# A change to a kernel

A Trainium2 kernel in raw Bass. Each change is traced through the code before it is run; then its result is given, and at the end why.

## The inputs

From the reference program:

~~~python
D_MODEL = 1024
BATCH = 1
SEQ = 256
DEPTH = 1
DEC_BATCH = 8
DEC_SEQ = 1
PAST_LEN = 2048
PAGE_SIZE = 128
CONV_DIM = D_MODEL
CONV_W = 3
HEAD_DIM = 64
N_HEADS = D_MODEL // HEAD_DIM
N_KV = max(N_HEADS // 8, 1)
GROUP = N_HEADS // N_KV
WINDOW = 128
ATTN_BLOCK = 128
ATTN_SCALE = HEAD_DIM ** -0.5
N_BUCKETS = 32
MAX_DISTANCE = 128
NEG_INF = -1e30
N_EXPERTS = 32
TOP_K = 4
D_EXPERT = D_MODEL
SWIGLU_ALPHA = 1.702
SWIGLU_LIMIT = 7.0
MOE_BLOCK = 128
EPS = 1e-5
IN_SPLITS = (CONV_DIM, CONV_DIM, CONV_DIM, N_HEADS * HEAD_DIM, N_KV * HEAD_DIM, N_KV * HEAD_DIM, D_MODEL, D_MODEL)
IN_DIM = sum(IN_SPLITS)
kernel_name = 'hybrid_shortconv_swa_moe_step'
_drawn_inputs = setup_inputs
def setup_inputs(seed: int = 0) -> dict:
    key = jax.random.key(seed)
    ks = jax.random.split(key, 24)
    def nrm(k, shape, s):
        return jax.random.normal(k, shape, jnp.float32) * s
    win_buf = min(WINDOW, PAST_LEN)
    return {
        'x_prompt': nrm(ks[0], (BATCH, SEQ, D_MODEL), 1.0),
        'x_sample': nrm(ks[1], (DEC_BATCH, DEC_SEQ, D_MODEL), 1.0),
        'state_conv': nrm(ks[2], (DEPTH, DEC_BATCH, CONV_W - 1, CONV_DIM), 1.0),
        'cache_k_win': nrm(ks[3], (DEPTH, DEC_BATCH, win_buf, N_KV, HEAD_DIM), 1.0),
        'cache_v_win': nrm(ks[4], (DEPTH, DEC_BATCH, win_buf, N_KV, HEAD_DIM), 1.0),
        'rel_bias': nrm(ks[5], (N_BUCKETS, N_HEADS), 0.5),
        'attn_norm_w': 1.0 + nrm(ks[6], (DEPTH, D_MODEL), 0.01),
        'w_in': nrm(ks[7], (DEPTH, D_MODEL, IN_DIM), D_MODEL ** -0.5),
        'conv_w': nrm(ks[8], (DEPTH, CONV_W, CONV_DIM), CONV_W ** -0.5),
        'q_norm_w': 1.0 + nrm(ks[9], (DEPTH, HEAD_DIM), 0.01),
        'k_norm_w': 1.0 + nrm(ks[10], (DEPTH, HEAD_DIM), 0.01),
        'sinks': nrm(ks[11], (DEPTH, N_HEADS), 0.5),
        'w_out': nrm(ks[12], (DEPTH, D_MODEL, D_MODEL), D_MODEL ** -0.5),
        'ffn_norm_w': 1.0 + nrm(ks[13], (DEPTH, D_MODEL), 0.01),
        'w_router': nrm(ks[14], (DEPTH, D_MODEL, N_EXPERTS), D_MODEL ** -0.5),
        'b_router': nrm(ks[15], (DEPTH, N_EXPERTS), 0.01),
        'w_up': nrm(ks[16], (DEPTH, N_EXPERTS, D_MODEL, 2 * D_EXPERT), D_MODEL ** -0.5),
        'b_up': nrm(ks[17], (DEPTH, N_EXPERTS, 2 * D_EXPERT), 0.01),
        'w_down': nrm(ks[18], (DEPTH, N_EXPERTS, D_EXPERT, D_MODEL), D_EXPERT ** -0.5),
        'b_down': nrm(ks[19], (DEPTH, N_EXPERTS, D_MODEL), 0.01),
    }
def setup_inputs(seed=0):
    import zlib
    import numpy as np
    out = dict(_drawn_inputs(seed))
    spreads = {}
    factors = {'q_norm_w': 8.0,
     'k_norm_w': 4.485,
     'sinks': 41.36,
     'b_up': 8.0,
     'b_down': 8.0,
     'b_router': 2.928}
    for name, (base, spread) in spreads.items():
        noise = np.random.default_rng([zlib.crc32(name.encode()), seed]).standard_normal(out[name].shape)
        drawn = base * np.exp(spread * noise) if base else spread * noise
        out[name] = __import__('jax').numpy.asarray(drawn.astype(out[name].dtype))
    for name, factor in factors.items():
        out[name] = (out[name] * factor).astype(out[name].dtype)
    return out
~~~

## The kernel

This version passes the check below. Parts that the changes do not touch are left out, as marked.

~~~python
from contextlib import ExitStack
import numpy as np
import concourse.bass as bass
from concourse import mybir
from concourse.alu_op_type import AluOpType as ALU
F32 = mybir.dt.float32
BF16 = mybir.dt.bfloat16
I32 = mybir.dt.int32
ACT = mybir.ActivationFunctionType
AX = mybir.AxisListType
D = 1024
SEQ, DEC = 256, 8
NT = SEQ + DEC
KT = D // 128
HD, NKV, GROUP = 64, 2, 8
NH = NKV * GROUP
WIN = 128
NBUCKET, MAXDIST = 32, 128
NE, TOPK = 32, 4
FF = 1024
EPS = 1e-5
NEG = -1e30
ALPHA, LIMIT = 1.702, 7.0
TOK = [(0, 128), (128, 128), (256, DEC)]
CAP = 64
PASSES = -(-NT // CAP)
PAIRS = NE // 2
SLOTS = 6
SLOT = 4096
W_IN_CHUNKS, W_OUT_CHUNKS = 13, 2
FIRST_CHUNKS = W_IN_CHUNKS + W_OUT_CHUNKS
UP_CHUNKS, DOWN_CHUNKS = KT, KT // 2
PAIR_CHUNKS = UP_CHUNKS + DOWN_CHUNKS
EXTRA = {4: 0, 5: 1, 8: 2}
FIRST_PAIR = {}
# ... lines 36 to 38 left out
LOOP_CHUNK = FIRST_CHUNKS - len(EXTRA)
XIN, BG, CG, QC, KC_, VC_, GC, GA = 0, 1024, 2048, 3072, 4096, 4224, 4352, 5376
C_ID, C_BLK, C_TRI, C_ONE, C_IOTA, C_BUCKET, C_SEL, C_HEAD, C_N = 0, 128, 256, 384, 512, 577, 705, 737, 865
V_ANORM, V_FNORM, V_CONV, V_QN, V_KN, V_N = 0, 8, 16, 40, 41, 42
# ... lines 43 to 60 left out
def tile_list():
    tiles = [("k", 0, 0, 0), ("v", 0, 1, 0)]
    groups = [("q", 0), ("q", 1), ("cg", 0), ("xin", 0), ("bg", 0), ("gc", 0),
              ("cg", 1), ("xin", 1), ("bg", 1), ("gc", 1), ("ga", 0), ("ga", 1)]
    for c, (kind, half) in enumerate(groups):
        tiles += [(kind, c + 1, j, 4 * half + j) for j in range(4)]
    return tiles
TILES = tile_list()
CHUNK_COL = {"q": QC, "cg": CG, "xin": XIN, "bg": BG, "gc": GC, "ga": GA}
UNITS = [(0, 0), (1, 0), (0, 4), (1, 4)]
SPLITS = 6
def plan():
    after = {n: [] for n in range(len(TILES))}
# ... lines 74 to 88 left out
    for n, what, part in ((14, "s_scores", 0), (15, "s_scores", 1), (16, "s_bias", 0), (18, "s_norm", 0),
                          (21, "s_turn", 0), (24, "s_values", 0), (31, "s_values", 1)):
# ... lines 91 to 100 left out
STEPS = plan()
COLS_FIRST = next(a for what, a in STEPS if what == "h_cols")
COLS = [(2, 0, 8), (0, 0, 4), (0, 4, 4), (1, 0, 4), (1, 4, 4)]
BRANCH = [("out", (2, 0)), ("out", (0, 0)), ("x_cols", 0), ("rms", 2), ("out", (1, 0)), ("x_cols", 1),
          ("logits", 2), ("out", (0, 1)), ("x_cols", 3), ("rms", 0), ("out", (1, 1)), ("x_cols", 2),
          ("x_cols", 4), ("rms", 1), ("logits", 0), ("logits", 1)]
FILLS_OF = {"tile": 0, "square_in": 0, "split": 0, "qknorm": 0, "scores": 0, "bias": 0, "exp": 0, "norm": 0, "turn": 0, "s_norm": 0, "out": 0, "rms": 0}
FILL, _n = {}, 0
for _s in STEPS + BRANCH + [("route", 0), ("gather", 0), ("gather", 1)]:
    _n += FILLS_OF.get(_s[0], 1)
    FILL[_s] = _n
PRE_FILLS = _n
PAIR_FILLS = 9
OUTPUTS = [(0, 0), (1, 0), (0, 1), (1, 1), (2, 0), (2, 1)]
BY_ACT = ("cg", "gc", "ga")
ACT_TILES = [sum(t[0] in BY_ACT for t in TILES[:n]) for n in range(len(TILES) + 1)]
DVE_TILES = [sum(t[0] not in BY_ACT for t in TILES[:n]) for n in range(len(TILES) + 1)]
XIN_END = [18, 34]
VECS = 6
class Count:
    def __init__(self, sem, base=0):
        self.sem, self.n = sem, base
    def next(self):
        self.n = self.n + 1
        return self.n
def build(nc, x_prompt, x_sample, state_conv, cache_k, cache_v, rel_bias, attn_norm_w, w_in, conv_w, q_norm_w,
          k_norm_w, sinks, w_out, ffn_norm_w, w_router, b_router, w_up, b_up, w_down, b_down, consts,
          y_prompt, y_sample, conv_prompt, k_prompt, v_prompt, conv_sample, k_sample, v_sample):
    with ExitStack() as ctx:
        def sb(name, shape, dt=F32):
            return ctx.enter_context(nc.sbuf_tensor(name, shape, dt))
        def sem(name):
            return ctx.enter_context(nc.semaphore(name))
        ring = sb("ring", [128, SLOTS, SLOT])
        x = sb("x", [128, 3, D])
        hn = sb("hn", [128, 3, D])
        cst = sb("cst", [128, C_N])
        rows = sb("rows", [128, 128])
        cols = sb("cols", [128, V_N])
        rb = sb("rb", [NBUCKET, NH])
        brouter = sb("brouter", [128, NE])
        sink = sb("sink", [128, NKV, GROUP])
        sink_col = sb("sink_col", [NH, 1])
        ssink = sb("ssink", [128, 1])
        conv_row = sb("conv_row", [128, D])
# ... lines 146 to 149 left out
        tmp = sb("tmp", [128, 2, NT])
        rt = sb("rt", [128, NT])
        stat = sb("stat", [128, 64])
        flag = sb("flag", [1, 4], I32)
        AREA = 8 * NT * 4 + KT * (NT + 2) + 2 * NT + 3 * 2048
        area = sb("area", [128, AREA])
        class Area:
            def __init__(self, at):
                self.at = at
            def take(self, n):
                self.at += n
                assert self.at <= AREA
                return area[:, self.at - n:self.at]
# ... lines 163 to 177 left out
        stab = sb("stab", [128, WIN])
# ... lines 179 to 182 left out
        two = Area(2 * KT * NT)
        xsT = two.take(1024).rearrange("p (k s) -> p k s", k=KT)
        extra0 = area[:, two.at:two.at + SLOT]
        act_out = two.take(FF)
        aT = two.take(1024).rearrange("p (k s) -> p k s", k=KT)
        y_pair = two.take(D)
        glu = two.take(FF)
        pick = two.take(3 * 128).rearrange("p (m e s) -> p m e s", m=3, e=2)
        gateT = two.take(NT)
        gpick = two.take(3 * 128).rearrange("p (m e s) -> p m e s", m=3, e=2)
        bias_down = two.take(D // 2).bitcast(BF16)
        assert two.at <= 3 * KT * NT + KT * (NT + 2) + 2 * NT + KT * NT
        two.at = 3 * KT * NT + KT * (NT + 2) + 2 * NT + KT * NT
# ... lines 196 to 200 left out
        NPOS = PASSES * NE + 2
        pos = two.take(3 * NPOS).rearrange("p (m e) -> p m e", m=3)
        sel = two.take(64).bitcast(BF16).rearrange("p (e s) -> p e s", e=2)
        bias_up = two.take(FF).bitcast(BF16)
        extra = [extra0, extra1, area[:, 0:SLOT]]
        lg = sb("lg", [128, 3, NE])
        mask = sb("mask", [128, 3, NE], BF16)
        count_w = sb("count_w", [128, 2, 128], BF16)
        t32 = sb("t32", [128, 3, NE])
# ... lines 210 to 217 left out
        pA = ctx.enter_context(nc.psum_tensor("pA", [128, 2048], F32))
        pB = ctx.enter_context(nc.psum_tensor("pB", [128, 2, 512], F32))
        pM = ctx.enter_context(nc.psum_tensor("pM", [128, 2, 512], F32))
        rev_dram = nc.dram_tensor("rev_scratch", (NH, 3 * WIN), F32, kind="Internal")
# ... lines 222 to 224 left out
        sink_loaded = sem("sink_loaded")
        ring_full = [sem(f"ring_full{s}") for s in range(SLOTS)]
        ring_free = sem("ring_free")
        extra_full = [sem(f"extra_full{n}") for n in range(len(EXTRA))]
        dve_step = sem("dve_step")
        bias_cast = sem("bias_cast")
        bias_left = sem("bias_left")
        misc_full = sem("misc_full")
        misc_free = sem("misc_free")
# ... lines 234 to 246 left out
        hn_ready = sem("hn_ready")
# ... lines 248 to 280 left out
        gpick_ready = sem("gpick_ready")
# ... lines 282 to 287 left out
        aT_ready = sem("aT_ready")
# ... lines 289 to 291 left out
        stored = sem("stored")
# ... lines 293 to 308 left out
        def filled(c):
            return 32 * (c // SLOTS + 1)
        @block.sync
        def _(sp):
            sp.dma_start(x[:, 0, :], x_prompt[0, 0:128, :]).then_inc(x_loaded[0], 16)
            sp.dma_start(x[0:DEC, 2, :], x_sample.rearrange("b t d -> (b t) d")).then_inc(x_loaded[2], 16)
            for row, src in ((V_QN, q_norm_w), (V_KN, k_norm_w)):
                sp.dma_start(rows[row:row + 1, :].rearrange("a (h d) -> a h d", h=2),
                             bass.AP(src.tensor, src.offset, [[0, 1], [0, 2], [1, HD]])).then_inc(vecs_loaded, 16)
            sp.dma_start(rb[:], rel_bias).then_inc(vecs_loaded, 16)
            for c in range(FIRST_CHUNKS):
# ... lines 320 to 328 left out
                for dst, src in parts:
                    sp.dma_start(dst, src).then_inc(ring_full[c % SLOTS], 16)
            up = w_up.rearrange("(i e) (k p) n -> e k i p n", e=2, p=128)
            down = w_down.rearrange("(i e) (k t p) n -> e k i p t n", e=2, t=2, p=128)
            def load(dst, full, j, i):
                for e in range(2):
                    d = dst[:, e * 2048:(e + 1) * 2048]
                    if j < UP_CHUNKS:
                        src = up[e, j, bass.ds(i, 1)].rearrange("a p n -> (a p) n")
                    else:
                        d = d.rearrange("p (t n) -> p t n", t=2)
                        src = down[e, j - UP_CHUNKS, bass.ds(i, 1)].rearrange("a p t n -> (a p) t n")
                    sp.dma_start(d, src).then_inc(full, 16)
            def pair(g, i):
                for j in range(PAIR_CHUNKS):
                    c = LOOP_CHUNK + j
                    sp.wait_ge(ring_free, PAIR_CHUNKS * g + (c - SLOTS + 1))
                    load(ring[:, c % SLOTS, :], ring_full[c % SLOTS], j, i)
            for j in range(PAIR_CHUNKS):
# ... lines 348 to 362 left out
            def store(fills):
                for m in range(2):
                    sp.wait_ge(misc_free, fills - len(OUTPUTS) + OUTPUTS.index((m, 1)) + 1)
                    sp.dma_start(y_prompt[0, 128 * m:128 * m + 128, :], x[:, m, :]).then_inc(final_stored, 16)
                sp.wait_ge(misc_free, fills)
                sp.dma_start(y_sample.rearrange("b t d -> (b t) d"), x[0:DEC, 2, :]).then_inc(final_stored, 16)
            store(PRE_FILLS + PAIR_FILLS * PAIRS)
            over = sp.value_load(flag[0:1, 0:1], min_val=0, max_val=1)
# ... lines 371 to 378 left out
        def _(pool):
            pool.dma_start(conv_row[0:2 * DEC, :],
                           state_conv.rearrange("b j d -> (b j) d")).then_inc(state_loaded, 16)
            pool.dma_start(k_cache, cache_k.rearrange("b s h d -> s b (h d)")).then_inc(k_cache_loaded, 16)
            pool.wait_ge(misc_free, FILL["bias_table", 0])
            pool.dma_start(rev_dram[:, :], rev_sb).then_inc(rev_stored, 16)
            pool.dma_start(w_router_sb[:], w_router.rearrange("(k p) e -> p k e", p=128)).then_inc(wr_loaded, 16)
            pool.dma_start(brouter[:], bass.AP(b_router.tensor, b_router.offset, [[0, 128], [1, NE]])).then_inc(wr_loaded, 16)
            pool.wait_ge(rev_stored, 16)
            def load_table(t0):
                for kv in range(NKV):
                    h0 = kv * GROUP + t0
                    src = bass.AP(rev_dram, h0 * 3 * WIN, [[1, 128], [3 * WIN, 4], [1, 2 * WIN]])
                    pool.dma_start(table[:, 4 * kv:4 * kv + 4, :], src).then_inc(table_loaded, 16)
            load_table(0)
            pool.wait_ge(misc_free, FILL["h_cols", 0])
            pool.dma_start(v_cache, cache_v.rearrange("b s h d -> s b (h d)")).then_inc(v_cache_loaded, 16)
            pool.dma_start(conv_sample[0, :, 0, :], state_conv[:, 1, :]).then_inc(stored, 16)
            pool.dma_start(k_sample[0, :, 0:WIN - 1].rearrange("b s h d -> b (s h d)"),
                           cache_k[:, 1:WIN].rearrange("b s h d -> b (s h d)")).then_inc(stored, 16)
            pool.dma_start(v_sample[0, :, 0:WIN - 1].rearrange("b s h d -> b (s h d)"),
                           cache_v[:, 1:WIN].rearrange("b s h d -> b (s h d)")).then_inc(stored, 16)
            pool.wait_ge(misc_free, FILL["v_rows", 0])
            pool.wait_ge(v_cache_loaded, 16)
            pool.dma_start(v_cache[0:1], v_row[0:DEC, 2, :]).then_inc(vnew_loaded, 16)
            pool.dma_start(v_prompt[0, 0].rearrange("s h d -> s (h d)"), v_last[:]).then_inc(v_last_stored, 16)
            pool.dma_start(v_sample[0, :, WIN - 1].rearrange("b h d -> b (h d)"), v_row[0:DEC, 2, :]).then_inc(stored, 16)
            pool.wait_ge(misc_free, FILL["k_rows", 0])
            pool.dma_start(k_prompt[0, 0].rearrange("s h d -> s (h d)"), k_row[:, 0, :]).then_inc(stored, 16)
            pool.dma_start(k_sample[0, :, WIN - 1].rearrange("b h d -> b (h d)"), k_row[0:DEC, 1, :]).then_inc(stored, 16)
            pool.wait_ge(prob_biased, 2)
            load_table(4)
            pool.wait_ge(misc_free, FILL["conv_rows", 1])
            pool.dma_start(conv_prompt[0, 0], conv_row[0:2, :]).then_inc(stored, 16)
            pool.dma_start(conv_sample[0, :, 1, :], conv_row[2:2 + DEC, :]).then_inc(stored, 16)
            pool.wait_ge(misc_free, FILL["values", 3])
            for src, raw, loaded in ((b_up, raw_up, bias_loaded[0]), (b_down, raw_down, bias_loaded[1])):
                for j in range(3):
                    pool.dma_start(raw[32 * j:32 * j + 32], src).then_inc(loaded, 16)
            pool.wait_ge(stored, 16 * 8)
# ... lines 419 to 524 left out
            def pair(g, i):
                for h in range(2):
                    f = slice(512 * h, 512 * h + 512)
                    act.wait_ge(glu_ready, 2 * g + (h + 1))
                    nc.scalar.activation(sig[:, f], glu[:, f], ACT.Sigmoid, scale=ALPHA).then_inc(sig_ready, 1)
                for h in range(2):
                    act.wait_ge(aT_full, 2 * g + (h + 1))
                    nc.scalar.activation(aT[:, 4 * h:4 * h + 4, :].rearrange("p k s -> p (k s)"),
                                         pA[:, 1024 * h:1024 * h + 512], ACT.Copy).then_inc(aT_ready, 1)
                act.wait_ge(down_done, 2 * g + 1)
                nc.scalar.activation(y_pair[:, 0:512], pB[:, 0, :], ACT.Copy).then_inc(y_ready, 1)
# ... lines 536 to 544 left out
        def _(dve):
            V = nc.vector
            step = Count(dve_step)
            def link(ins):
                ins.then_inc(dve_step, 1)
                dve.wait_ge(dve_step, step.next())
            misc = Count(misc_full)
            def misc_bank():
                n = misc.next()
                dve.wait_ge(misc_full, n)
                return pM[:, (n - 1) % 2, :]
# ... lines 556 to 576 left out
            def columns(n, scale):
                m, k0, nk = COLS[n]
                t0, r = TOK[m]
                src = misc_bank()[:, 0:nk * r].rearrange("p (k n) -> p k n", k=nk)
                dst = hT[:, k0:k0 + nk, t0:t0 + r]
                if scale is None:
                    return V.tensor_copy(dst, src)
                return V.tensor_tensor(dst, src, cols[:, scale + k0:scale + k0 + nk].unsqueeze(2)
                                       .to_broadcast([128, nk, r]), ALU.mult)
# ... lines 586 to 756 left out
            for what, a in BRANCH:
# ... lines 758 to 787 left out
                elif what == "logits":
# ... lines 789 to 804 left out
                    link(V.scalar_tensor_tensor(out=e, in0=rank[rows_, :], scalar=stat[rows_, 56 + a:57 + a],
                                                in1=e, op0=ALU.is_le, op1=ALU.mult))
                    V.tensor_tensor(c, c, e, ALU.add).then_inc(mask_ready, 1)
                    V.tensor_scalar(stat[rows_, 52 + a:53 + a], top8[rows_, a, 0:1], -1.0, None,
                                    ALU.mult).then_inc(ex_in, 1)
            b = misc_bank()
            V.scalar_tensor_tensor(out=t32[:, 0:2, :].rearrange("p m e -> p (m e)"), in0=b[:, 0:2 * NE], scalar=1.0,
                                   in1=mask[:, 0:2, :].rearrange("p m e -> p (m e)"), op0=ALU.add, op1=ALU.mult)
            link(V.scalar_tensor_tensor(out=t32[0:DEC, 2, :], in0=b[0:DEC, 2 * NE:3 * NE], scalar=1.0,
                                        in1=mask[0:DEC, 2, :], op0=ALU.add, op1=ALU.mult))
            def picks(place, first):
                iota = cst[:, C_IOTA + first:C_IOTA + first + CAP].unsqueeze(1).unsqueeze(1)
                return V.tensor_tensor(pick, iota.to_broadcast([128, 3, 2, CAP]),
                                       place.unsqueeze(3).to_broadcast([128, 3, 2, CAP]), ALU.is_equal)
            picks(t32[:, :, 0:2], 1).then_inc(pick_ready, 1)
            V.memset(pos[:, :, PASSES * NE:], -1.0)
            V.tensor_scalar(pos[:, :, 0:NE], t32[:], -1.0, None, ALU.add)
# ... lines 822 to 832 left out
            link(V.tensor_reduce(stat[:, 60:61], b[:, 3 * NE:4 * NE], AX.X, ALU.max))
            link(V.tensor_scalar(flag_f32[:], stat[0:1, 60:61], float(CAP), None, ALU.is_gt))
            V.tensor_copy(flag[0:1, 0:1], flag_f32[:]).then_inc(misc_free, 1)
            fw = cols[:, V_FNORM:V_FNORM + KT].unsqueeze(2).to_broadcast([128, KT, 128])
            def gathered(half, b):
                return V.tensor_tensor(xsT[:, 4 * half:4 * half + 4, :], b.rearrange("p (k s) -> p k s", k=4),
                                       fw[:, 4 * half:4 * half + 4, :], ALU.mult)
            for half in range(2):
                gathered(half, misc_bank()).then_inc(misc_free, 1)
            misc0 = misc.n
            assert misc0 == PRE_FILLS, misc0
            step0 = step.n
            LINKS = 4
            def pair(g, i):
                n = 0
                base = step0 + LINKS * g
                def link(ins):
                    nonlocal n
                    n += 1
                    ins.then_inc(dve_step, 1)
                    dve.wait_ge(dve_step, base + n)
                def bank(k):
                    dve.wait_ge(misc_full, PAIR_FILLS * g + (misc0 + k + 1))
                    return pM[:, (misc0 + k) % 2, :]
                V.tensor_copy(sel[0:96], cst[0:96, C_SEL:C_SEL + NE][:, bass.ds(i * 2, 2)].unsqueeze(2)
                              .to_broadcast([96, 2, CAP])).then_inc(sel_ready, 1)
                dve.wait_ge(pick_ready, g + 1)
                V.tensor_tensor(gpick, pick, gate[:, :, bass.ds(i * 2, 2)].unsqueeze(3)
                                .to_broadcast([128, 3, 2, CAP]), ALU.mult).then_inc(gpick_ready, 1)
                dve.wait_ge(gpick_ready, g + 1)
                picks(pos[:, :, bass.ds((g + 1) * 2, 2)], 0).then_inc(pick_ready, 1)
                u = pA[:].rearrange("p (f two) -> p two f", two=2)
                for h in range(2):
                    f = slice(512 * h, 512 * h + 512)
                    dve.wait_ge(up_done, 2 * g + (h + 1))
                    V.tensor_scalar(glu[:, f], u[:, 0, f], LIMIT, None, ALU.min).then_inc(glu_ready, 1)
                    link(V.tensor_scalar(lin[:, f], u[:, 1, f], -LIMIT, LIMIT, ALU.max, ALU.min))
                    dve.wait_ge(glu_ready, 2 * g + (h + 1))
                    link(V.scalar_tensor_tensor(out=lin[:, f], in0=lin[:, f], scalar=1.0, in1=glu[:, f],
                                                op0=ALU.add, op1=ALU.mult))
                    dve.wait_ge(sig_ready, 2 * g + (h + 1))
                    V.tensor_tensor(act_out[:, f], lin[:, f], sig[:, f], ALU.mult).then_inc(a_ready, 1)
                for half in range(2):
                    gathered(half, bank(half)).then_inc(misc_free, 1)
                V.tensor_copy(gateT, bank(2)[:, 0:NT]).then_inc(misc_free, 1)
                dve.wait_ge(down_done, 2 * g + 2)
                V.tensor_copy(y_pair[:, 512:1024], pB[:, 1, :]).then_inc(y_ready_dve, 1)
                for k, (m, h) in enumerate(OUTPUTS):
                    r = TOK[m][1]
                    xs = x[0:r, m, 512 * h:512 * h + 512]
                    V.tensor_tensor(xs, bank(3 + k)[0:r], xs, ALU.add).then_inc(misc_free, 1)
                dve.wait_ge(misc_free, PAIR_FILLS * g + (misc0 + PAIR_FILLS))
                assert n == LINKS
            with dve.Fori(0, PAIRS) as i:
                pair(i, i)
            dve.wait_ge(misc_free, FILL["route", 0])
            over = dve.value_load(flag[0:1, 0:1], min_val=0, max_val=1)
            with dve.If(over > 0):
# ... lines 891 to 895 left out
        def _(pe):
            fills = Count(misc_full)
            def misc_bank():
                if fills.n >= 2:
                    pe.wait_ge(misc_free, fills.n - 1)
                return pM[:, (fills.next() - 1) % 2, :]
            def matmul(out, w, m, start=True, stop=True):
                return pe.matmul(out, w, m, start=start, stop=stop, skip_group_check=True)
            def tr(out, src):
                return pe.transpose(out, src, ident[0:src.shape[0], 0:src.shape[0]])
            def columns(n, src, b):
                m, k0, nk = COLS[n]
                r = TOK[m][1]
                mms = [tr(b[:, r * k:r * k + r], src[0:r, m, 128 * (k0 + k):128 * (k0 + k) + 128]) for k in range(nk)]
                mms[-1].then_inc(misc_full, 1)
                return mms[0]
            def keep_busy(w, m, n):
                for _ in range(n):
                    matmul(pB[:, 0, 0:m.shape[1]], w, m)
# ... lines 915 to 1103 left out
            for m in range(4):
# ... lines 1105 to 1108 left out
                for s in range(min(m, 2) + 1):
                    rs = TOK[s][1]
                    mm = matmul(b[0:out_rows, NE * m:NE * m + NE], count_w[0:rs, int(s != m), 0:out_rows], mask[0:rs, s, :],
                                start=(s == 0), stop=(s == min(m, 2)))
            mm.then_inc(misc_full, 1)
            def gather(bank, half):
                b = bank(half)
                for k in range(4):
                    f = 128 * (4 * half + k)
                    for m, (_, r) in enumerate(TOK):
                        mm = matmul(b[:, 128 * k:128 * k + 128], hn[0:r, m, f:f + 128],
                                    pick[0:r, m].rearrange("p e s -> p (e s)"), start=(m == 0), stop=(m == 2))
                mm.then_inc(misc_full, 1)
            keep_busy(count_w[:, 0, :], count_w[:].rearrange("p a n -> p (a n)"), 12)
            pe.wait_ge(pick_ready, 1)
            pe.wait_ge(hn_ready, 3)
            for half in range(2):
                gather(lambda _: misc_bank(), half)
# ... lines 1127 to 1129 left out
            def pair(g, i, first=False):
                def bank(k):
                    pe.wait_ge(misc_free, PAIR_FILLS * g + (misc0 + k - 1))
                    return pM[:, (misc0 + k) % 2, :]
                def chunk(j):
                    if first and j in EXTRA:
                        pe.wait_ge(extra_full[EXTRA[j]], 32)
                        return extra[EXTRA[j]], False
                    if first:
                        c = FIRST_PAIR[j]
                        pe.wait_ge(ring_full[c % SLOTS], filled(c))
                    else:
                        c = LOOP_CHUNK + j
                        pe.wait_ge(ring_full[c % SLOTS], 64 * g + filled(c))
                    return ring[:, c % SLOTS, :], True
                for k in range(UP_CHUNKS):
                    if k % 4 == 0:
                        pe.wait_ge(misc_free, PAIR_FILLS * g + (misc0 - 1 + k // 4))
                    w, in_ring = chunk(k)
                    if k == UP_CHUNKS - 1:
                        pe.wait_ge(sel_ready, g + 1)
                    for n in range(4):
                        for e in range(2):
                            mm = matmul(pA[64 * e:64 * e + 64, 512 * n:512 * n + 512], xsT[:, k, 64 * e:64 * e + 64],
                                        w[:, 2048 * e + 512 * n:2048 * e + 512 * n + 512],
                                        start=(k == 0), stop=False)
                        if k == UP_CHUNKS - 1:
                            if n == 3 and in_ring:
                                mm.then_inc(ring_free, 1)
                            mm = matmul(pA[:, 512 * n:512 * n + 512], sel[0:96].rearrange("p e s -> p (e s)"),
                                        bias_up[0:96, 512 * n:512 * n + 512], start=False)
                            if n % 2:
                                mm.then_inc(up_done, 1)
                    if k < UP_CHUNKS - 1 and in_ring:
                        mm.then_inc(ring_free, 1)
                pe.wait_ge(pick_ready, g + 2)
                for half in range(2):
                    gather(bank, half)
                    pe.wait_ge(a_ready, 2 * g + (half + 1))
                    for k in range(4):
                        f = 128 * (4 * half + k)
                        mm = tr(pA[:, 1024 * half + 128 * k:1024 * half + 128 * k + 128], act_out[:, f:f + 128])
# ... lines 1172 to 1174 left out
                for m, (t0, r) in enumerate(TOK):
                    mm = tr(b[:, t0:t0 + r], gpick[0:r, m].rearrange("p e s -> p (e s)"))
                mm.then_inc(misc_full, 1)
                for k in range(KT):
                    if k % 4 == 0:
                        pe.wait_ge(aT_ready, 2 * g + (k // 4 + 1))
                    if k % 2 == 0:
                        w, in_ring = chunk(UP_CHUNKS + k // 2)
                    for n in range(2):
                        for e in range(2):
                            o = 2048 * e + 1024 * (k % 2) + 512 * n
                            mm = matmul(pB[64 * e:64 * e + 64, n, :], aT[:, k, 64 * e:64 * e + 64],
                                        w[:, o:o + 512], start=(k == 0), stop=False)
                        if k == KT - 1:
                            if n == 1 and in_ring:
                                mm.then_inc(ring_free, 1)
                            mm = matmul(pB[:, n, :], sel[0:96].rearrange("p e s -> p (e s)"),
                                        bias_down[0:96, 512 * n:512 * n + 512], start=False)
                            mm.then_inc(down_done, 1)
                    if k % 2 and k < KT - 1 and in_ring:
                        mm.then_inc(ring_free, 1)
                pe.wait_ge(misc_free, PAIR_FILLS * g + (misc0 + 3))
                for k, (m, h) in enumerate(OUTPUTS):
                    t0, r = TOK[m]
                    b = bank(3 + k)
                    if m == 0:
                        pe.wait_ge((y_ready, y_ready_dve)[h], g + 1)
                    matmul(b[0:r, :], gateT[:, t0:t0 + r], y_pair[:, 512 * h:512 * h + 512]).then_inc(misc_full, 1)
            pair(0, 0, first=True)
            with pe.Fori(1, PAIRS) as i:
                pair(i, i)
            pe.wait_ge(misc_free, FILL["route", 0])
            over = pe.value_load(flag[0:1, 0:1], min_val=0, max_val=1)
            with pe.If(over > 0):
# ... lines 1209 to 1211 left out
_INS = ["x_prompt", "x_sample", "state_conv", "cache_k_win", "cache_v_win", "rel_bias", "attn_norm_w", "w_in",
        "conv_w", "q_norm_w", "k_norm_w", "sinks", "w_out", "ffn_norm_w", "w_router", "b_router", "w_up", "b_up",
        "w_down", "b_down"]
_BY_LAYER = set(_INS) - {"x_prompt", "x_sample", "rel_bias"}
_OUTS = [(1, SEQ, D), (DEC, 1, D), (1, 1, 2, D), (1, 1, WIN, NKV, HD), (1, 1, WIN, NKV, HD),
         (1, DEC, 2, D), (1, DEC, WIN, NKV, HD), (1, DEC, WIN, NKV, HD)]
def kernel(**inputs):
# ... lines 1219 to 1222 left out
    for name in _INS:
        a = np.ascontiguousarray(inputs[name])
        arrays["in_" + name] = a
        ap = nc.dram_tensor("in_" + name, a.shape, F32, kind="ExternalInput").ap()
        args.append(ap[0] if name in _BY_LAYER else ap)
    arrays["in_consts"] = constants()
    args.append(nc.dram_tensor("in_consts", (128, C_N), F32, kind="ExternalInput").ap())
    for n, shape in enumerate(_OUTS):
        args.append(nc.dram_tensor(f"out_{n}", shape, F32, kind="ExternalOutput").ap())
# ... lines 1232 to 1235 left out
~~~

## The check

Each version is built for the chip and then run in the instruction-level simulator with its race detector on. The run must end, and the outputs must be finite and agree with the reference within bounds. A version can fail by a data race, a semaphore race, a deadlock, NaN or inf, wrong values, a read of memory that it has not written, or a refusal by the build. The simulator fills memory that was never written with NaN and refuses most reads of bytes that still belong to an earlier tile.

## Change 1, to the kernel above

~~~diff
--- before.py
+++ after.py
@@ -30,6 +30,7 @@
 W_IN_CHUNKS, W_OUT_CHUNKS = 13, 2
 FIRST_CHUNKS = W_IN_CHUNKS + W_OUT_CHUNKS
 UP_CHUNKS, DOWN_CHUNKS = KT, KT // 2
+UP_ROWS, DOWN_ROWS = 2, 4
 PAIR_CHUNKS = UP_CHUNKS + DOWN_CHUNKS
 EXTRA = {4: 0, 5: 1, 8: 2}
 FIRST_PAIR = {}
@@ -37,6 +38,12 @@
     if _j not in EXTRA:
         FIRST_PAIR[_j] = FIRST_CHUNKS + len(FIRST_PAIR)
 LOOP_CHUNK = FIRST_CHUNKS - len(EXTRA)
+def filled(c):
+    proj = sum(n % SLOTS == c % SLOTS for n in range(min(c + 1, FIRST_CHUNKS)))
+    experts = sum(n % SLOTS == c % SLOTS for n in range(FIRST_CHUNKS, c + 1))
+    return 32 * proj + 16 * experts
+def loop_filled(j):
+    return filled(LOOP_CHUNK + PAIR_CHUNKS + j) - 16 * PAIR_CHUNKS // SLOTS
 XIN, BG, CG, QC, KC_, VC_, GC, GA = 0, 1024, 2048, 3072, 4096, 4224, 4352, 5376
 C_ID, C_BLK, C_TRI, C_ONE, C_IOTA, C_BUCKET, C_SEL, C_HEAD, C_N = 0, 128, 256, 384, 512, 577, 705, 737, 865
 V_ANORM, V_FNORM, V_CONV, V_QN, V_KN, V_N = 0, 8, 16, 40, 41, 42
@@ -106,12 +113,12 @@
           ("x_cols", 4), ("rms", 1), ("logits", 0), ("logits", 1)]
 FILLS_OF = {"tile": 0, "square_in": 0, "split": 0, "qknorm": 0, "scores": 0, "bias": 0, "exp": 0, "norm": 0, "turn": 0, "s_norm": 0, "out": 0, "rms": 0}
 FILL, _n = {}, 0
-for _s in STEPS + BRANCH + [("route", 0), ("gather", 0), ("gather", 1)]:
+for _s in STEPS + BRANCH + [("route", 0), ("gather", 0), ("gather", 1), ("x_turn", 0), ("x_turn", 1)]:
     _n += FILLS_OF.get(_s[0], 1)
     FILL[_s] = _n
 PRE_FILLS = _n
-PAIR_FILLS = 9
-OUTPUTS = [(0, 0), (1, 0), (0, 1), (1, 1), (2, 0), (2, 1)]
+PAIR_FILLS = 10
+OUTPUTS = [(0, 0), (1, 0), (0, 1), (1, 1)]
 BY_ACT = ("cg", "gc", "ga")
 ACT_TILES = [sum(t[0] in BY_ACT for t in TILES[:n]) for n in range(len(TILES) + 1)]
 DVE_TILES = [sum(t[0] not in BY_ACT for t in TILES[:n]) for n in range(len(TILES) + 1)]
@@ -139,6 +146,7 @@
         cols = sb("cols", [128, V_N])
         rb = sb("rb", [NBUCKET, NH])
         brouter = sb("brouter", [128, NE])
+        fnorm = sb("fnorm", [128, KT])
         sink = sb("sink", [128, NKV, GROUP])
         sink_col = sb("sink_col", [NH, 1])
         ssink = sb("ssink", [128, 1])
@@ -181,6 +189,7 @@
         vR = yc[:, 0, 0:SEQ]
         sprobT = sb("sprobT", [128, 128])
         two = Area(2 * KT * NT)
+        xrow = conv_row
         xsT = two.take(1024).rearrange("p (k s) -> p k s", k=KT)
         extra0 = area[:, two.at:two.at + SLOT]
         act_out = two.take(FF)
@@ -188,6 +197,7 @@
         y_pair = two.take(D)
         glu = two.take(FF)
         pick = two.take(3 * 128).rearrange("p (m e s) -> p m e s", m=3, e=2)
+        spare = area[:, two.at:two.at + D // 2]
         gateT = two.take(NT)
         gpick = two.take(3 * 128).rearrange("p (m e s) -> p m e s", m=3, e=2)
         bias_down = two.take(D // 2).bitcast(BF16)
@@ -203,6 +213,11 @@
         sel = two.take(64).bitcast(BF16).rearrange("p (e s) -> p e s", e=2)
         bias_up = two.take(FF).bitcast(BF16)
         extra = [extra0, extra1, area[:, 0:SLOT]]
+        s_parts = tmp[:].rearrange("p a n -> p (a n)")[:, 0:D // 2].bitcast(BF16)
+        s_rest = xrow
+        s_part = spare.bitcast(BF16)
+        s_pos = rt[:, 0:NPOS]
+        s_pick = stab[:, 0:CAP].bitcast(BF16).rearrange("p (e s) -> p e s", e=2)
         lg = sb("lg", [128, 3, NE])
         mask = sb("mask", [128, 3, NE], BF16)
         count_w = sb("count_w", [128, 2, 128], BF16)
@@ -222,6 +237,7 @@
         x_loaded = [sem(f"x_loaded{m}") for m in range(3)]
         consts_loaded = sem("consts_loaded")
         vecs_loaded = sem("vecs_loaded")
+        fnorm_loaded = sem("fnorm_loaded")
         sink_loaded = sem("sink_loaded")
         ring_full = [sem(f"ring_full{s}") for s in range(SLOTS)]
         ring_free = sem("ring_free")
@@ -278,6 +294,8 @@
         route_ready = sem("route_ready")
         bias_loaded = [sem("bias_up_loaded"), sem("bias_down_loaded")]
         pick_ready = sem("pick_ready")
+        s_pick_ready = sem("s_pick_ready")
+        s_parts_ready = sem("s_parts_ready")
         gpick_ready = sem("gpick_ready")
         sel_ready = sem("sel_ready")
         up_done = sem("up_done")
@@ -306,8 +324,6 @@
             col = CHUNK_COL[kind] + t * 128
             dst = ring[:, c % SLOTS, :].rearrange("p (k n) -> p k n", k=KT)
             return [(dst[:, k:k + 4], w[:, k:k + 4, col:col + 512]) for k in (0, 4)]
-        def filled(c):
-            return 32 * (c // SLOTS + 1)
         @block.sync
         def _(sp):
             sp.dma_start(x[:, 0, :], x_prompt[0, 0:128, :]).then_inc(x_loaded[0], 16)
@@ -328,17 +344,12 @@
                     parts = [(dst[:, t:t + 4], wo[:, t:t + 4]) for t in (0, 4)]
                 for dst, src in parts:
                     sp.dma_start(dst, src).then_inc(ring_full[c % SLOTS], 16)
-            up = w_up.rearrange("(i e) (k p) n -> e k i p n", e=2, p=128)
-            down = w_down.rearrange("(i e) (k t p) n -> e k i p t n", e=2, t=2, p=128)
+            up = w_up.rearrange("(i e) (j p r) n -> e j i p (r n)", e=2, p=128, r=UP_ROWS)
+            down = w_down.rearrange("(i e) (j p r) n -> e j i p (r n)", e=2, p=128, r=DOWN_ROWS)
             def load(dst, full, j, i):
-                for e in range(2):
-                    d = dst[:, e * 2048:(e + 1) * 2048]
-                    if j < UP_CHUNKS:
-                        src = up[e, j, bass.ds(i, 1)].rearrange("a p n -> (a p) n")
-                    else:
-                        d = d.rearrange("p (t n) -> p t n", t=2)
-                        src = down[e, j - UP_CHUNKS, bass.ds(i, 1)].rearrange("a p t n -> (a p) t n")
-                    sp.dma_start(d, src).then_inc(full, 16)
+                rows_of, n = (up, j) if j < UP_CHUNKS else (down, j - UP_CHUNKS)
+                src = rows_of[n % 2, n // 2, bass.ds(i, 1)].rearrange("a p n -> (a p) n")
+                sp.dma_start(dst, src).then_inc(full, 16)
             def pair(g, i):
                 for j in range(PAIR_CHUNKS):
                     c = LOOP_CHUNK + j
@@ -362,7 +373,7 @@
                 pair(i, i)
             def store(fills):
                 for m in range(2):
-                    sp.wait_ge(misc_free, fills - len(OUTPUTS) + OUTPUTS.index((m, 1)) + 1)
+                    sp.wait_ge(misc_free, fills - len(OUTPUTS) + OUTPUTS.index((m, 1)))
                     sp.dma_start(y_prompt[0, 128 * m:128 * m + 128, :], x[:, m, :]).then_inc(final_stored, 16)
                 sp.wait_ge(misc_free, fills)
                 sp.dma_start(y_sample.rearrange("b t d -> (b t) d"), x[0:DEC, 2, :]).then_inc(final_stored, 16)
@@ -384,6 +395,8 @@
             pool.dma_start(rev_dram[:, :], rev_sb).then_inc(rev_stored, 16)
             pool.dma_start(w_router_sb[:], w_router.rearrange("(k p) e -> p k e", p=128)).then_inc(wr_loaded, 16)
             pool.dma_start(brouter[:], bass.AP(b_router.tensor, b_router.offset, [[0, 128], [1, NE]])).then_inc(wr_loaded, 16)
+            pool.dma_start(fnorm[:].rearrange("p (j r) -> p j r", r=UP_ROWS),
+                           ffn_norm_w.rearrange("(j p r) -> p j r", p=128, r=UP_ROWS)).then_inc(fnorm_loaded, 16)
             pool.wait_ge(rev_stored, 16)
             def load_table(t0):
                 for kv in range(NKV):
@@ -807,6 +820,17 @@
                     V.tensor_tensor(c, c, e, ALU.add).then_inc(mask_ready, 1)
                     V.tensor_scalar(stat[rows_, 52 + a:53 + a], top8[rows_, a, 0:1], -1.0, None,
                                     ALU.mult).then_inc(ex_in, 1)
+            V.memset(s_parts[0:96], 0.0)
+            link(V.memset(s_pos[0:96], -1.0))
+            dve.wait_ge(stored, 16 * 8)
+            dve.wait_ge(hn_ready, 1)
+            h_s, r_s, p_s = hn[0:DEC, 2, :], s_rest[0:DEC], s_part[0:DEC]
+            link(V.tensor_copy(s_parts[0:DEC], h_s))
+            link(V.tensor_tensor(r_s, h_s, s_parts[0:DEC], ALU.subtract))
+            link(V.tensor_copy(p_s, r_s))
+            V.tensor_copy(s_parts[32:32 + DEC], p_s)
+            link(V.tensor_tensor(r_s, r_s, p_s, ALU.subtract))
+            V.tensor_copy(s_parts[64:64 + DEC], r_s).then_inc(s_parts_ready, 1)
             b = misc_bank()
             V.scalar_tensor_tensor(out=t32[:, 0:2, :].rearrange("p m e -> p (m e)"), in0=b[:, 0:2 * NE], scalar=1.0,
                                    in1=mask[:, 0:2, :].rearrange("p m e -> p (m e)"), op0=ALU.add, op1=ALU.mult)
@@ -817,6 +841,14 @@
                 return V.tensor_tensor(pick, iota.to_broadcast([128, 3, 2, CAP]),
                                        place.unsqueeze(3).to_broadcast([128, 3, 2, CAP]), ALU.is_equal)
             picks(t32[:, :, 0:2], 1).then_inc(pick_ready, 1)
+            def s_picks(place):
+                iota = cst[0:96, C_IOTA:C_IOTA + CAP].unsqueeze(1)
+                return V.tensor_tensor(s_pick[0:96], iota.to_broadcast([96, 2, CAP]),
+                                       place.unsqueeze(2).to_broadcast([96, 2, CAP]), ALU.is_equal)
+            for j in range(3):
+                ins = V.tensor_scalar(s_pos[32 * j:32 * j + DEC, 0:NE], t32[0:DEC, 2, :], -1.0, None, ALU.add)
+            link(ins)
+            s_picks(s_pos[0:96, 0:2]).then_inc(s_pick_ready, 1)
             V.memset(pos[:, :, PASSES * NE:], -1.0)
             V.tensor_scalar(pos[:, :, 0:NE], t32[:], -1.0, None, ALU.add)
             for n, a in enumerate((2, 0, 1)):
@@ -830,15 +862,23 @@
                 link(V.tensor_scalar(g, g, stat[rows_, 61:62], None, ALU.mult))
             for q in range(1, PASSES):
                 V.tensor_scalar(pos[:, :, q * NE:(q + 1) * NE], t32[:], -1.0 - CAP * q, None, ALU.add)
+                for j in range(3):
+                    V.tensor_scalar(s_pos[32 * j:32 * j + DEC, q * NE:(q + 1) * NE], t32[0:DEC, 2, :], -1.0 - CAP * q, None,
+                                    ALU.add)
             link(V.tensor_reduce(stat[:, 60:61], b[:, 3 * NE:4 * NE], AX.X, ALU.max))
             link(V.tensor_scalar(flag_f32[:], stat[0:1, 60:61], float(CAP), None, ALU.is_gt))
             V.tensor_copy(flag[0:1, 0:1], flag_f32[:]).then_inc(misc_free, 1)
-            fw = cols[:, V_FNORM:V_FNORM + KT].unsqueeze(2).to_broadcast([128, KT, 128])
+            fw = fnorm[:].unsqueeze(2).to_broadcast([128, KT, 128])
             def gathered(half, b):
+                return V.tensor_copy(xrow[:, 512 * half:512 * half + 512], b)
+            def x_turned(half, b):
                 return V.tensor_tensor(xsT[:, 4 * half:4 * half + 4, :], b.rearrange("p (k s) -> p k s", k=4),
                                        fw[:, 4 * half:4 * half + 4, :], ALU.mult)
             for half in range(2):
                 gathered(half, misc_bank()).then_inc(misc_free, 1)
+            dve.wait_ge(fnorm_loaded, 16)
+            for half in range(2):
+                x_turned(half, misc_bank()).then_inc(misc_free, 1)
             misc0 = misc.n
             assert misc0 == PRE_FILLS, misc0
             step0 = step.n
@@ -861,6 +901,7 @@
                                 .to_broadcast([128, 3, 2, CAP]), ALU.mult).then_inc(gpick_ready, 1)
                 dve.wait_ge(gpick_ready, g + 1)
                 picks(pos[:, :, bass.ds((g + 1) * 2, 2)], 0).then_inc(pick_ready, 1)
+                s_picks(s_pos[0:96, bass.ds((g + 1) * 2, 2)]).then_inc(s_pick_ready, 1)
                 u = pA[:].rearrange("p (f two) -> p two f", two=2)
                 for h in range(2):
                     f = slice(512 * h, 512 * h + 512)
@@ -877,10 +918,16 @@
                 V.tensor_copy(gateT, bank(2)[:, 0:NT]).then_inc(misc_free, 1)
                 dve.wait_ge(down_done, 2 * g + 2)
                 V.tensor_copy(y_pair[:, 512:1024], pB[:, 1, :]).then_inc(y_ready_dve, 1)
+                for half in range(2):
+                    x_turned(half, bank(3 + half)).then_inc(misc_free, 1)
                 for k, (m, h) in enumerate(OUTPUTS):
-                    r = TOK[m][1]
-                    xs = x[0:r, m, 512 * h:512 * h + 512]
-                    V.tensor_tensor(xs, bank(3 + k)[0:r], xs, ALU.add).then_inc(misc_free, 1)
+                    xo = x[:, m, 512 * h:512 * h + 512]
+                    V.tensor_tensor(xo, bank(5 + k), xo, ALU.add).then_inc(misc_free, 1)
+                b = bank(9)
+                for h in range(2):
+                    xo = x[0:DEC, 2, 512 * h:512 * h + 512]
+                    ins = V.tensor_tensor(xo, b[32 * h:32 * h + DEC], xo, ALU.add)
+                ins.then_inc(misc_free, 1)
                 dve.wait_ge(misc_free, PAIR_FILLS * g + (misc0 + PAIR_FILLS))
                 assert n == LINKS
             with dve.Fori(0, PAIRS) as i:
@@ -1113,17 +1160,33 @@
             mm.then_inc(misc_full, 1)
             def gather(bank, half):
                 b = bank(half)
-                for k in range(4):
-                    f = 128 * (4 * half + k)
-                    for m, (_, r) in enumerate(TOK):
-                        mm = matmul(b[:, 128 * k:128 * k + 128], hn[0:r, m, f:f + 128],
-                                    pick[0:r, m].rearrange("p e s -> p (e s)"), start=(m == 0), stop=(m == 2))
+                f = slice(512 * half, 512 * half + 512)
+                for m in range(2):
+                    matmul(b[:], pick[:, m].rearrange("p e s -> p (e s)"), hn[:, m, f], start=(m == 0), stop=False)
+                return b, f
+            def gather_sample(b, f):
+                matmul(b[:], s_pick[0:96].rearrange("p e s -> p (e s)"), s_parts[0:96, f],
+                       start=False).then_inc(misc_full, 1)
+            def x_turn(b, half):
+                for k in range(4 * half, 4 * half + 4):
+                    f = 256 * (k // 2)
+                    o = 128 * (k % 4)
+                    mm = tr(b[:, o:o + 128], xrow[:, f + k % 2:f + 256:2])
                 mm.then_inc(misc_full, 1)
             keep_busy(count_w[:, 0, :], count_w[:].rearrange("p a n -> p (a n)"), 12)
             pe.wait_ge(pick_ready, 1)
             pe.wait_ge(hn_ready, 3)
             for half in range(2):
-                gather(lambda _: misc_bank(), half)
+                part = gather(lambda _: misc_bank(), half)
+                if half == 0:
+                    pe.wait_ge(s_parts_ready, 1)
+                    pe.wait_ge(s_pick_ready, 1)
+                gather_sample(*part)
+            pe.wait_ge(misc_free, FILL["gather", 0])
+            for half in range(2):
+                b = misc_bank()
+                pe.wait_ge(misc_free, FILL["gather", half])
+                x_turn(b, half)
             misc0 = fills.n
             assert misc0 == PRE_FILLS, misc0
             pe.wait_ge(bias_cast, SPLITS)
@@ -1133,42 +1196,49 @@
                     return pM[:, (misc0 + k) % 2, :]
                 def chunk(j):
                     if first and j in EXTRA:
-                        pe.wait_ge(extra_full[EXTRA[j]], 32)
+                        pe.wait_ge(extra_full[EXTRA[j]], 16)
                         return extra[EXTRA[j]], False
                     if first:
                         c = FIRST_PAIR[j]
                         pe.wait_ge(ring_full[c % SLOTS], filled(c))
                     else:
                         c = LOOP_CHUNK + j
-                        pe.wait_ge(ring_full[c % SLOTS], 64 * g + filled(c))
+                        pe.wait_ge(ring_full[c % SLOTS], 16 * PAIR_CHUNKS // SLOTS * g + loop_filled(j))
                     return ring[:, c % SLOTS, :], True
-                for k in range(UP_CHUNKS):
+                for k in range(KT):
                     if k % 4 == 0:
-                        pe.wait_ge(misc_free, PAIR_FILLS * g + (misc0 - 1 + k // 4))
-                    w, in_ring = chunk(k)
-                    if k == UP_CHUNKS - 1:
+                        if first:
+                            pe.wait_ge(misc_free, FILL["x_turn", k // 4])
+                        else:
+                            pe.wait_ge(misc_free, PAIR_FILLS * g + (misc0 - PAIR_FILLS + 4 + k // 4))
+                    if k % UP_ROWS == 0:
+                        w = [chunk(k + e) for e in range(2)]
+                    if k == KT - 1:
                         pe.wait_ge(sel_ready, g + 1)
                     for n in range(4):
+                        o = 2048 * (k % UP_ROWS) + 512 * n
                         for e in range(2):
                             mm = matmul(pA[64 * e:64 * e + 64, 512 * n:512 * n + 512], xsT[:, k, 64 * e:64 * e + 64],
-                                        w[:, 2048 * e + 512 * n:2048 * e + 512 * n + 512],
-                                        start=(k == 0), stop=False)
-                        if k == UP_CHUNKS - 1:
-                            if n == 3 and in_ring:
+                                        w[e][0][:, o:o + 512], start=(k == 0), stop=False)
+                            if k % UP_ROWS == UP_ROWS - 1 and n == 3 and w[e][1]:
                                 mm.then_inc(ring_free, 1)
-                            mm = matmul(pA[:, 512 * n:512 * n + 512], sel[0:96].rearrange("p e s -> p (e s)"),
-                                        bias_up[0:96, 512 * n:512 * n + 512], start=False)
+                        if k == KT - 1:
+                            for e in range(2):
+                                mm = matmul(pA[64 * e:64 * e + 64, 512 * n:512 * n + 512], sel[0:96, e, :],
+                                            bias_up[0:96, 512 * n:512 * n + 512], start=False)
                             if n % 2:
                                 mm.then_inc(up_done, 1)
-                    if k < UP_CHUNKS - 1 and in_ring:
-                        mm.then_inc(ring_free, 1)
                 pe.wait_ge(pick_ready, g + 2)
                 for half in range(2):
-                    gather(bank, half)
+                    part = gather(bank, half)
+                    if half == 0:
+                        pe.wait_ge(s_pick_ready, g + 2)
+                    gather_sample(*part)
+                for half in range(2):
                     pe.wait_ge(a_ready, 2 * g + (half + 1))
                     for k in range(4):
-                        f = 128 * (4 * half + k)
-                        mm = tr(pA[:, 1024 * half + 128 * k:1024 * half + 128 * k + 128], act_out[:, f:f + 128])
+                        o = 1024 * half + 128 * k
+                        mm = tr(pA[:, o:o + 128], act_out[:, 512 * half + k:512 * half + 512:DOWN_ROWS])
                     mm.then_inc(aT_full, 1)
                 b = bank(2)
                 pe.wait_ge(gpick_ready, g + 1)
@@ -1176,30 +1246,33 @@
                     mm = tr(b[:, t0:t0 + r], gpick[0:r, m].rearrange("p e s -> p (e s)"))
                 mm.then_inc(misc_full, 1)
                 for k in range(KT):
-                    if k % 4 == 0:
-                        pe.wait_ge(aT_ready, 2 * g + (k // 4 + 1))
-                    if k % 2 == 0:
-                        w, in_ring = chunk(UP_CHUNKS + k // 2)
+                    if k % DOWN_ROWS == 0:
+                        pe.wait_ge(aT_ready, 2 * g + (k // DOWN_ROWS + 1))
+                        w = [chunk(UP_CHUNKS + 2 * (k // DOWN_ROWS) + e) for e in range(2)]
                     for n in range(2):
+                        o = 1024 * (k % DOWN_ROWS) + 512 * n
                         for e in range(2):
-                            o = 2048 * e + 1024 * (k % 2) + 512 * n
                             mm = matmul(pB[64 * e:64 * e + 64, n, :], aT[:, k, 64 * e:64 * e + 64],
-                                        w[:, o:o + 512], start=(k == 0), stop=False)
+                                        w[e][0][:, o:o + 512], start=(k == 0), stop=False)
+                            if k % DOWN_ROWS == DOWN_ROWS - 1 and n == 1 and w[e][1]:
+                                mm.then_inc(ring_free, 1)
                         if k == KT - 1:
-                            if n == 1 and in_ring:
-                                mm.then_inc(ring_free, 1)
-                            mm = matmul(pB[:, n, :], sel[0:96].rearrange("p e s -> p (e s)"),
-                                        bias_down[0:96, 512 * n:512 * n + 512], start=False)
+                            for e in range(2):
+                                mm = matmul(pB[64 * e:64 * e + 64, n, :], sel[0:96, e, :],
+                                            bias_down[0:96, 512 * n:512 * n + 512], start=False)
                             mm.then_inc(down_done, 1)
-                    if k % 2 and k < KT - 1 and in_ring:
-                        mm.then_inc(ring_free, 1)
-                pe.wait_ge(misc_free, PAIR_FILLS * g + (misc0 + 3))
+                for half in range(2):
+                    x_turn(bank(3 + half), half)
                 for k, (m, h) in enumerate(OUTPUTS):
                     t0, r = TOK[m]
-                    b = bank(3 + k)
+                    b = bank(5 + k)
                     if m == 0:
                         pe.wait_ge((y_ready, y_ready_dve)[h], g + 1)
                     matmul(b[0:r, :], gateT[:, t0:t0 + r], y_pair[:, 512 * h:512 * h + 512]).then_inc(misc_full, 1)
+                b = bank(9)
+                for h in range(2):
+                    mm = matmul(b[32 * h:32 * h + DEC, :], gateT[:, SEQ:NT], y_pair[:, 512 * h:512 * h + 512])
+                mm.then_inc(misc_full, 1)
             pair(0, 0, first=True)
             with pe.Fori(1, PAIRS) as i:
                 pair(i, i)
~~~

### Trace

1. The diff in order, facts only.
- Constants: `UP_ROWS, DOWN_ROWS = 2, 4`. `filled` moves to module level, and `loop_filled` is new. Two "x_turn" fills are added, `PAIR_FILLS` goes 9 to 10, and `OUTPUTS` drops to four.
- Buffers: new `fnorm` [128, 8]. Aliases: `xrow` on `conv_row`, `s_parts` on `tmp`, `s_part` on `spare`, `s_pos` on `rt`, `s_pick` on `stab`.
- Semaphores: `fnorm_loaded`, `s_pick_ready`, `s_parts_ready`.
- SP: one 16-count DMA per expert chunk, and a new `store` index. Pool: loads `fnorm`.
- DVE: three-way split of the sample rows, `s_picks`, `gathered` into `xrow`, `x_turned` into `xsT`, combined sample output.
- PE: token-major gather, `x_turn`, two chunks held at once, strided transposes, bias matmuls split by expert.

2. Weight layout. Up chunk n holds expert n%2 and rows 256(n//2)+2p+r. PE at k=2 takes `chunk(2)` and `chunk(3)`, which are j=1 for e=0 and 1. `x_turn` for k=2 reads `xrow[:, 256:512:2]` and for k=3 `xrow[:, 257:512:2]`, 128 columns each. `fnorm[p, 2j+r]` is weight 256j+2p+r, so all three agree. For down, row = 512j+4p+r. The transpose takes `act_out[:, 512*half + k:...:4]`, the chunks are 8,9 then 10,11, and `o = 1024*(k%4)+512n` ends at 4096. These agree too.

3. Ring counts. `filled(0)`=32. `filled(15)`: slot 3 had n=3,9, so 64+16=80. For g=1, j=0, the true chunk is 15+9=24. Slot 0 gives 3·32 (0,6,12) plus 2·16 (18,24) = 128. The wait is 32+`loop_filled(0)` = 32+(128-32) = 128. Each later pair adds two loads, 32. Extras wait 16, matching `load`; their call sites are left out.

4. Does holding two chunks break the frees? For up, e=0 is freed on its last matmul at odd k, n=3, then e=1. For down it is k%4==3, n=1. The order is chunk order and the total is 12, or 9 in the first pair. SP needs `ring_free` 16 for chunk 21, and PE gives it at k=1 after chunks 15 and 16 only. No cycle. Extra 8 stays in use through k=3, in `area[:, 0:4096]`, while the pair buffers `two` takes start at 4224.

5. Extra 0 covers area columns 5248 to 9344: `act_out`, `aT`, `y_pair`, `glu`. The first write there is `glu`, after `up_done`, which follows every up chunk. Closed.

6. Misc banks. An even `PAIR_FILLS` keeps the alternation. Fills k: 0,1 gather; 2 gateT; 3,4 x_turn; 5..8 outputs; 9 sample. DVE consumes in this order. PE `bank(3)` waits misc0+10g+2, so both `gathered` copies are finished before `xrow` is read. `bank(4)` waits +3, so `gateT` is written before the output matmuls; this replaces the removed explicit wait. `bank(0)` of the next pair waits for fill 8, same bank.

7. `xsT`: at g=1 PE waits misc0+10-10+4 = misc0+4 and +5, the frees of fills 3 and 4. The first pair waits `FILL["x_turn", 0/1]`. DVE overwrites `xsT` only after the fill-3 increment, which PE issues after its up matmuls. The Trainium skill's tensor page has matmuls complete in program order, so this holds.

8. `xrow` overwrite in the next pair: DVE already waited for fills 3 and 4 of the previous pair. `s_pick` overwrite: the previous gather incremented `misc_full` on its sample matmul, and DVE waited for that. `s_pick_ready` values are 1 before the loop and g+2 in pair g, matching PE.

9. Is `conv_row` free when `s_rest` is written? `stored` DMAs: three cache shifts, v sample, k prompt, k sample, two conv stores = 8. DVE waits `16 * 8`, the full total, and each depends only on earlier fills. The DMA page requires the full count, which this is. Closed, with no cycle.

10. Sample split. `s_parts` is 512 fp32 words, 1024 bf16, zeroed on 96 rows. Each dependent step (high part, residual, second part, second residual) is separated by `link`. The unlinked `s_parts` memset and the copy into rows 32..39 precede linked DVE instructions in a FIFO. Three bf16 parts carry 24 bits, so the selected rows stay accurate. `s_pos` is -1 outside the eight rows of each of the three parts. NPOS = 5·32+2 = 162 fits 264, and the last slice 160:162 stays -1. `s_pick` rows 0:96 are all written. No NaN enters.

11. Does the `hn_ready` 1 wait cover tile 2? `BRANCH` runs ("rms", 2) first; the incrementing lines are left out. That order supports it.

12. `spare` is columns 9728..10240, over `gateT` and `gpick`. Both are later DVE writes, after `p_s` is consumed. The earlier tenant, and users of `tmp`, `rt` and `stab`, are left out. DVE has consumed the last logits fill by then, so preceding PE reads are finished; ACT or Pool users cannot be checked.

13. Outputs. Sample matmuls write partitions 0..7 and 32..39 of one bank, different quadrants, so each start clears only its own, by the PSUM page. DVE adds `b[32:40]` from PSUM with `xo` at partition 0: one PSUM and one SBUF input, so the two-SBUF-input quadrant rule is not engaged. `store` waits F-2 and F-1 for (0,1) and (1,1); fill 5+k is number F-4+k, giving F-2 and F-1.

14. Bias split: `sel[0:96, e, :]` is [96, 64] into the matching half, and the last matmul carries `up_done` or `down_done`. `LINKS` stays 4. PE and DVE each add two fills before `misc0`, matching `PRE_FILLS`. Space grows by 32 bytes for `fnorm`; the total cannot be formed.

15. Every printed count, layout and reuse closes. The riskiest new access is the reuse of `conv_row` as `s_rest` and `xrow`, closed by `dve.wait_ge(stored, 16 * 8)` and `bank(3)`. What remains is the unseen earlier use of `tmp`, `rt`, `stab` and `spare`, a possible race only. The forecast is a pass.

Verdict before the run: it passes the check (chance of passing: 80 in 100).

### Result

The version passed the check. It also gave the right result on a Trainium2 chip.

## Why change 1 passed

A near version failed with a data race:

~~~text
RaceCondition: Single-core race (core 0)
WRITE(area) without proper synchronization with prior op WRITE(area) that updates extra_full0 to 16, but this WRITE only waited on extra_full0 >= 0. The prior op is SDMA packets on HWDGE queue of SP (qSPDynamicHW) engines 0,1,2,3,4,5,6,7,8,9,10,11,12,13,14,15 (#39 on engine 0).
Prior Instruction I-106 :  SP DMACopy wait:S[misc_free]>=34 out=[dt.float32@area_set+5248:[[17248, 128], [1, 4096]]] in=[dt.float32@in_w_up_set+1048576:[[4096, 128], [1, 4096]]] queue=qSPDynamicHW mode=Copy oob_is_err=True cce_op=AluOpType.bypass single_packet=False ant_dge_precooked=True  update:S[extra_full0]+=16
[cut]
~~~

From that version to this one:

~~~diff
--- before.py
+++ after.py
@@ -198,4 +198,5 @@
         glu = two.take(FF)
         pick = two.take(3 * 128).rearrange("p (m e s) -> p m e s", m=3, e=2)
+        spare = area[:, two.at:two.at + D // 2]
         gateT = two.take(NT)
         gpick = two.take(3 * 128).rearrange("p (m e s) -> p m e s", m=3, e=2)
@@ -214,6 +215,6 @@
         extra = [extra0, extra1, area[:, 0:SLOT]]
         s_parts = tmp[:].rearrange("p a n -> p (a n)")[:, 0:D // 2].bitcast(BF16)
-        s_rest = act_out
-        s_part = glu[:, 0:D // 2].bitcast(BF16)
+        s_rest = xrow
+        s_part = spare.bitcast(BF16)
         s_pos = rt[:, 0:NPOS]
         s_pick = stab[:, 0:CAP].bitcast(BF16).rearrange("p (e s) -> p e s", e=2)
@@ -822,4 +823,5 @@
             V.memset(s_parts[0:96], 0.0)
             link(V.memset(s_pos[0:96], -1.0))
+            dve.wait_ge(stored, 16 * 8)
             dve.wait_ge(hn_ready, 1)
             h_s, r_s, p_s = hn[0:DEC, 2, :], s_rest[0:DEC], s_part[0:DEC]
@@ -873,5 +875,4 @@
                 return V.tensor_tensor(xsT[:, 4 * half:4 * half + 4, :], b.rearrange("p (k s) -> p k s", k=4),
                                        fw[:, 4 * half:4 * half + 4, :], ALU.mult)
-            dve.wait_ge(stored, 16 * 8)
             for half in range(2):
                 gathered(half, misc_bank()).then_inc(misc_free, 1)
~~~

The new sample split needs DVE scratch before the pair loop. At that point the area slot `extra0` already belongs to an expert-weight DMA. `two` starts at 4224 and `xsT` takes 1024, so `extra0` is columns 5248 to 9344, exactly over `act_out`, `aT`, `y_pair` and `glu`.

The near version set `s_rest = act_out` and `s_part = glu[:, 0:D // 2].bitcast(BF16)`. Its message shows I-106 writing 4096 columns from area+5248 and adding 16 to `extra_full0`. It also shows a later WRITE(area) that had waited only for `extra_full0 >= 0`. That writer is cut from the message. It is likely the first DVE write of `r_s`, since nothing in the DVE code printed before it waits on `extra_full[0]`.

Here `s_rest = xrow`, which is `conv_row`, and `spare` is columns 9728 to 10240, past the slot's end at 9344. The new owner of the risk is `conv_row`, which two conv stores read. The wait `dve.wait_ge(stored, 16 * 8)` therefore moves ahead of the split. All eight counted DMAs must finish to reach 128.

The rule is the DMA page's: only the full count shows that a DMA has landed. The message applies it to a write over the destination.

The trace in hindsight. The forecast was right. Steps 5, 9 and 12 decide it: the slot's range, the eight `stored` DMAs, and `spare` at 9728..10240. Both ranges and the count recompute. Step 9 says that each `stored` DMA depends only on earlier fills, which is too narrow: Pool also waits for `rev_stored`, `v_cache_loaded` and, ahead of the two conv stores, `prob_biased`. The run ended, so none of these closes a cycle.

Step 5 is false in "after `up_done`, which follows every up chunk". The DVE wait for the first half of `glu` is met by the first `up_done`, at k=7, n=1, before n=2 and n=3 of chunks 6 and 7. What protects `extra0` is that chunk 4 is last read at k=5.

Step 12 rested on left-out lines for users of `tmp`, `rt`, `stab` and the earlier tenant of `spare`. Step 11 rested on the printed order of `BRANCH`. The pass settles those doubts for the simulator, and the chip run gave the right result.

To carry over. When a change borrows a buffer as early scratch, compute its column range against every prefetch DMA destination aliased there, and check that the borrowing engine waits, itself or through a signal from an engine that has waited, for the full count of any DMA still writing or reading those bytes.
